# Second norm's gain moved from per-column scales to rows sharing the mix-square buffer, with the projection tail and statistics reordered in `finish`

A Trainium2 kernel in raw Bass, reviewed for correctness before it was run.

## The reference

~~~python
import jax, jax.numpy as jnp
from jax import lax
import numpy as np
D_MODEL = 1024
BATCH = 1
SEQ = 2048
DEPTH = 1
DEC_BATCH = 1
DEC_SEQ = 512
PAST_LEN = 128
N_META = 16
EPS = 1e-6
CONV_WIDTH = 3 * D_MODEL // 8
CONV_HEADS = 6
POOL_GROUPS = 4
POOL_WINDOWS = (2, 4, 8, 16)
POOL_WIDTH = 3 * D_MODEL // 8
POOL_GROUP_DIM = POOL_WIDTH // POOL_GROUPS
FOURIER_HEADS = 4
FOURIER_WIDTH = D_MODEL - CONV_WIDTH - POOL_WIDTH
FOURIER_HEAD_DIM = FOURIER_WIDTH // FOURIER_HEADS
MIX_WIDTH = CONV_WIDTH + POOL_WIDTH + FOURIER_WIDTH
IN_WIDTH = 3 * CONV_WIDTH + POOL_WIDTH + FOURIER_WIDTH
D_FF = -(-8 * D_MODEL // (3 * 256)) * 256
kernel_name = "hymba_conv_pool_fourier_encoder"
def _rms(x):
    xf = x.astype(jnp.float32)
    return xf * lax.rsqrt(jnp.mean(xf * xf, axis=-1, keepdims=True) + EPS)
def _rmsnorm(x, g):
    return (_rms(x) * g.astype(jnp.float32)).astype(x.dtype)
def _short_conv(u, w):
    up = jnp.pad(u, ((0, 0), (1, 1), (0, 0)))
    return up[:, :-2] * w[0] + up[:, 1:-1] * w[1] + up[:, 2:] * w[2]
def _centred_mean_minus_self(u, window):
    L = u.shape[1]
    left = window // 2
    right = window - 1 - left
    uf = u.astype(jnp.float32)
    cs = jnp.pad(jnp.cumsum(uf, axis=1), ((0, 0), (1, 0), (0, 0)))
    csp = jnp.pad(cs, ((0, 0), (left, right), (0, 0)), mode="edge")
    hi = csp[:, left + right + 1:left + right + 1 + L]
    lo = csp[:, :L]
    pos = jnp.arange(L)
    cnt = (jnp.minimum(pos + right, L - 1) - jnp.maximum(pos - left, 0) + 1).astype(jnp.float32)
    return ((hi - lo) / cnt[None, :, None] - uf).astype(u.dtype)
def _multiscale_pool(u, pool_w, pool_scale):
    outs = []
    for gi, win in enumerate(POOL_WINDOWS):
        ug = u[..., gi * POOL_GROUP_DIM:(gi + 1) * POOL_GROUP_DIM]
        outs.append(_centred_mean_minus_self(ug, win) @ pool_w[gi])
    return jnp.concatenate(outs, axis=-1) * pool_scale
def _fourier(u):
    B_, L, _ = u.shape
    uh = u.astype(jnp.float32).reshape(B_, L, FOURIER_HEADS, FOURIER_HEAD_DIM).transpose(0, 2, 1, 3)
    f = jnp.fft.fft2(uh, axes=(-2, -1), norm="ortho").real
    return f.transpose(0, 2, 1, 3).reshape(B_, L, FOURIER_WIDTH).astype(u.dtype)
def _layer(h, norm1_g, w_in, conv_w, pool_w, pool_scale, mix_g, w_out, norm2_g, w_gate_up, w_down):
    u = _rmsnorm(h, norm1_g)
    z = u @ w_in
    c0 = CONV_WIDTH
    xa, gb, gc = z[..., :c0], z[..., c0:2 * c0], z[..., 2 * c0:3 * c0]
    xp = z[..., 3 * c0:3 * c0 + POOL_WIDTH]
    xf = z[..., 3 * c0 + POOL_WIDTH:]
    a = gb * _short_conv(gc * xa, conv_w)
    p = _multiscale_pool(xp, pool_w, pool_scale)
    f = _fourier(xf)
    mix = jnp.concatenate([_rms(a), _rms(p), _rms(f)], axis=-1) * mix_g.astype(jnp.float32)
    h = h + mix.astype(h.dtype) @ w_out
    v = _rmsnorm(h, norm2_g)
    gu = v @ w_gate_up
    gate, up = gu[..., :D_FF], gu[..., D_FF:]
    return h + (jax.nn.silu(gate) * up) @ w_down
def _trunk(x, meta_tokens, norm1_g, w_in, conv_w, pool_w, pool_scale, mix_g, w_out, norm2_g, w_gate_up, w_down, final_g):
    B_ = x.shape[0]
    meta = jnp.broadcast_to(meta_tokens.astype(x.dtype)[None], (B_, N_META, D_MODEL))
    h = jnp.concatenate([meta, x], axis=1)
    for l in range(DEPTH):
        h = _layer(h, norm1_g[l], w_in[l], conv_w[l], pool_w[l], pool_scale[l], mix_g[l],
                   w_out[l], norm2_g[l], w_gate_up[l], w_down[l])
    return _rmsnorm(h, final_g)[:, N_META:]
def setup_inputs(seed: int = 0) -> dict:
    key = jax.random.key(seed)
    ks = jax.random.split(key, 16)
    f32 = jnp.float32
    nrm = lambda k, shape, s: jax.random.normal(k, shape, f32) * s
    return {
        "x_prompt": nrm(ks[0], (BATCH, SEQ, D_MODEL), 1.0),
        "x_sample": nrm(ks[1], (DEC_BATCH, DEC_SEQ, D_MODEL), 1.0),
        "meta_tokens": nrm(ks[2], (N_META, D_MODEL), 1.0),
        "norm1_g": 1.0 + nrm(ks[3], (DEPTH, D_MODEL), 0.02),
        "w_in": nrm(ks[4], (DEPTH, D_MODEL, IN_WIDTH), D_MODEL ** -0.5),
        "conv_w": nrm(ks[5], (DEPTH, 3, CONV_WIDTH), 3 ** -0.5),
        "pool_w": nrm(ks[6], (DEPTH, POOL_GROUPS, POOL_GROUP_DIM, POOL_GROUP_DIM), POOL_GROUP_DIM ** -0.5),
        "pool_scale": 1.0 + nrm(ks[7], (DEPTH, POOL_WIDTH), 0.1),
        "mix_g": 1.0 + nrm(ks[8], (DEPTH, MIX_WIDTH), 0.02),
        "w_out": nrm(ks[9], (DEPTH, MIX_WIDTH, D_MODEL), MIX_WIDTH ** -0.5),
        "norm2_g": 1.0 + nrm(ks[10], (DEPTH, D_MODEL), 0.02),
        "w_gate_up": nrm(ks[11], (DEPTH, D_MODEL, 2 * D_FF), D_MODEL ** -0.5),
        "w_down": nrm(ks[12], (DEPTH, D_FF, D_MODEL), D_FF ** -0.5),
        "final_g": 1.0 + nrm(ks[13], (D_MODEL,), 0.02),
    }
def reference(x_prompt, x_sample, meta_tokens, norm1_g, w_in, conv_w, pool_w, pool_scale, mix_g,
              w_out, norm2_g, w_gate_up, w_down, final_g):
    y_prompt = _trunk(x_prompt, meta_tokens, norm1_g, w_in, conv_w, pool_w, pool_scale, mix_g,
                      w_out, norm2_g, w_gate_up, w_down, final_g)
    y_sample = _trunk(x_sample, meta_tokens, norm1_g, w_in, conv_w, pool_w, pool_scale, mix_g,
                      w_out, norm2_g, w_gate_up, w_down, final_g)
    return (y_prompt, y_sample)
_drawn_inputs = setup_inputs
def setup_inputs(seed=0):
    import zlib
    import numpy as np
    out = dict(_drawn_inputs(seed))
    spreads = {}
    factors = {'norm1_g': 2.941, 'mix_g': 3.879, 'norm2_g': 5.215, 'final_g': 2.739}
    for name, (base, spread) in spreads.items():
        noise = np.random.default_rng([zlib.crc32(name.encode()), seed]).standard_normal(out[name].shape)
        drawn = base * np.exp(spread * noise) if base else spread * noise
        out[name] = __import__('jax').numpy.asarray(drawn.astype(out[name].dtype))
    for name, factor in factors.items():
        out[name] = (out[name] * factor).astype(out[name].dtype)
    return out
~~~

## The kernel before

This version passed the check below.

Parts that the change does not touch are left out, as marked.

~~~python
from contextlib import ExitStack
import numpy as np
import concourse.bass as bass
from concourse import mybir
from concourse.alu_op_type import AluOpType as ALU
ACT = mybir.ActivationFunctionType
F32 = mybir.dt.float32
F32R = mybir.dt.float32r
P = 128
D = 1024
KD = D // P
META = 16
SEQ, DEC = 2048, 512
L1, L2 = META + SEQ, META + DEC
T = 512
NT = T // P
NB1 = SEQ // T
NBLK = (SEQ + DEC) // T
CONV = 3 * D // 8
GROUP = CONV // 4
FOUR = D - 2 * CONV
HD = FOUR // 4
DFF = -(-8 * D // (3 * 256)) * 256
MF = DFF // P
EPS = 1e-6
NPAN = 3 * CONV // P
KCH = 344
NCH = 3
K2 = L2 // 2
WINDOWS = (2, 4, 8, 16)
UNITS = 4 + MF + MF // 2
# ... lines 32 to 43 left out
def prepare(nc, c, w_hi, w_lo):
    RAW = 3
    with ExitStack() as ctx:
        sb = lambda n, s, d=F32: ctx.enter_context(nc.sbuf_tensor(n + "_sb", s, d))
        sem = lambda n: ctx.enter_context(nc.semaphore(n))
# ... lines 49 to 51 left out
        bank = ctx.enter_context(nc.psum_tensor("fold_bank", [P, 8, 512], F32))
# ... lines 53 to 72 left out
        def _(act):
            for n, j in enumerate(panels):
                act.wait_ge(raw_landed[n % RAW], 16 * (n // RAW + 1))
                act.activation(w_hi[:, j, :, :], raw[:, n % RAW, :].rearrange("p (k n) -> p k n", k=KD),
                               ACT.Copy).then_inc(hi_made, 1)
                if n == 5:
                    for g in range(4):
# ... lines 80 to 85 left out
        def _(dve):
            for n, j in enumerate(panels):
                dve.wait_ge(hi_made, n + 1)
                dve.tensor_tensor(w_lo[:, j, :, :], raw[:, n % RAW, :].rearrange("p (k n) -> p k n", k=KD),
                                  w_hi[:, j, :, :].bitcast(F32), ALU.subtract).then_inc(lo_made, 1)
                if n == 5:
                    for g in range(4):
# ... lines 93 to 107 left out
def project(nc, c, w_hi, w_lo, ident, half, eps):
    HALO = 8
    W = META + T
    ROUNDS = NBLK + 1
    with ExitStack() as ctx:
        sb = lambda n, s, d=F32: ctx.enter_context(nc.sbuf_tensor(n + "_sb", s, d))
        sem = lambda n: ctx.enter_context(nc.semaphore(n))
# ... lines 115 to 134 left out
        bank = ctx.enter_context(nc.psum_tensor("proj_bank", [P, 8, 512], F32))
# ... lines 136 to 147 left out
        ORDER = [q for t in range(3) for q in (t, 6 + t, 3 + t)] + [NPAN + t for t in range(3)]
        READS = {0: "act", 1: "dve", 2: "act"}
# ... lines 150 to 153 left out
        def tile(r, t):
            return 4 * r - 3 + t if not isinstance(r, int) or r else 0
        def rounds(eng, body, flush=None):
            body(0, META, False)
            with eng.Fori(1, NB1 + 1) as r:
# ... lines 159 to 165 left out
        def _(sp):
            for dst, name in ((ident[:, :], "ident"), (g1[:, :], "norm1_rows"), (cw[:, :, :], "conv_cols"),
                              (ps[:, :], "pool_scale_cols"), (icnt[:, :], "inv_counts"),
                              (half[:, :], "minus_half"), (eps[:, :], "eps")):
                sp.dma_start(dst, c[name]).then_inc(consts, 16)
            sp.dma_start(xt[0:META, 0, :], c["meta"]).then_inc(landed[0], 16)
            for s in (*mix_stored, *xf_stored):
# ... lines 173 to 209 left out
        @block.gpsimd
        def _(pool):
            pool.wait_ge(consts, 16 * 7)
            def rms(n, rows, t):
                pool.wait_ge(squared, n + 1)
                pool.tensor_tensor(ms[0:rows, t:t + 1], msq[0:rows, t:t + 1], eps[0:rows, :], ALU.add)\
                    .then_inc(rstd_step, 1)
                pool.wait_ge(rstd_step, n + 1)
                pool.tensor_tensor(rstd[0:rows, t:t + 1], ms[0:rows, t:t + 1], half[0:rows, 0:1], ALU.pow)\
                    .then_inc(rstd_made, 1)
# ... lines 220 to 224 left out
        def _(act):
            act.wait_ge(consts, 16 * 7)
            act.nop().then_inc(xf_read, 1)
            def square(r, t, rows=P):
# ... lines 229 to 234 left out
            def body(r, n, more):
# ... lines 236 to 239 left out
                for t in range(tiles):
                    for h in range(2):
                        act.wait_ge(transposed, 2 * tile(r, t) + h + 1)
                        act.activation(u_hi[:, 4 * h:4 * h + 4, P * t:P * t + rows],
                                       bank[:, 6 + h, :].rearrange("p (k n) -> p k n", k=4)[:, :, 0:rows],
                                       ACT.Copy).then_inc(u_hi_made, 1)
                for i in range(12):
                    q, t = i % 3, i // 3 if i < 9 else i - 9
# ... lines 248 to 262 left out
                    if last and i == 2:
                        act.wait_ge(tail_made, 1)
                    act.activation(dst, bank[:, i % 4, 0:n], ACT.Copy).then_inc(read_act, 1)
                    if more and i in (2, 5, 8, 9):
                        t2 = {2: 0, 5: 1, 8: 2, 9: 3}[i]
                        square(r + 1, t2)
                for t in range(tiles):
# ... lines 270 to 275 left out
                    else:
                        act.wait_ge(xf_stored[s], 16 * (2 * r - 2 + t // 2 + 2))
                    act.activation(xf_st[0:rows, s, :], bank[0:rows, 4 + s, 0:FOUR], ACT.Copy).then_inc(xf_read, 1)
            square(0, 0, META)
            rounds(act, body)
        @block.vector
        def _(dve):
            dve.wait_ge(consts, 16 * 7)
            STEPS = 3 * 3 + 3 * 8
            TAIL_STEPS = 3 + 3 * 4 + 3 * 10 + 3
            def norm(r, t, rows=P):
                dve.wait_ge(rstd_made, tile(r, t) + 1)
                dve.scalar_tensor_tensor(out=xt[0:rows, t, :], in0=xt[0:rows, t, :], scalar=rstd[0:rows, t:t + 1],
                                         in1=g1[0:rows, :], op0=ALU.mult, op1=ALU.mult).then_inc(normed, 1)
            def conv(ch, t, dst, n, out_sem):
                g = lambda d: gated[:, t, HALO + d:HALO + d + n]
                ch.step(dve.tensor_scalar(dst, g(-1), cw[:, t, 0:1], None, ALU.mult))
# ... lines 293 to 305 left out
            def body(r, n, more):
# ... lines 307 to 312 left out
                for t in range(tiles):
                    for h in range(2):
                        dve.wait_ge(u_hi_made, 2 * tile(r, t) + h + 1)
                        dst = u_lo[:, 4 * h:4 * h + 4, P * t:P * t + rows]
                        dve.tensor_tensor(dst, bank[:, 6 + h, :].rearrange("p (k n) -> p k n", k=4)[:, :, 0:rows],
                                          u_hi[:, 4 * h:4 * h + 4, P * t:P * t + rows].bitcast(F32),
                                          ALU.subtract).then_inc(u_lo_made, 1)
                for t in range(3):
                    dve.wait_ge(panel_done, 12 * r + 3 * t + 2)
                    dve.wait_ge(read_act, 9 * r + 2 * t + 1)
                    dve.tensor_tensor(gated[:, t, off:off + n], bank[:, (3 * t + 1) % 4, 0:n], xa[:, 0:n],
                                      ALU.mult).then_inc(gated_made, 1)
                    dve.wait_ge(gated_made, 3 * r + t + 1)
                    if not is_meta:
# ... lines 327 to 395 left out
        def _(pe):
            pe.wait_ge(consts, 16 * 7)
            def body(r, n, more):
                is_meta = isinstance(r, int) and r == 0
# ... lines 400 to 434 left out
def fourier(nc, c):
    TILES = NT * NBLK + 1
    RING = 3
    CH = KCH
    with ExitStack() as ctx:
        sb = lambda n, s, d=F32: ctx.enter_context(nc.sbuf_tensor(n + "_sb", s, d))
        sem = lambda n: ctx.enter_context(nc.semaphore(n))
# ... lines 442 to 455 left out
        bank = ctx.enter_context(nc.psum_tensor("dft_bank", [P, 8, 512], F32))
# ... lines 457 to 466 left out
        PER = len(S1)
        USES = [len(range(s, PER, RING)) for s in range(RING)]
# ... lines 469 to 484 left out
        def _(sp):
# ... lines 486 to 488 left out
            sp.dma_start(xf[0:META, TILES - 1, :], c["xf"][TILES - 1, 0:META, :]).then_inc(xf_landed, 16)
            sp.dma_start(heads[:, :, :], c["head_tables"]).then_inc(consts, 16)
            def step(ch, i, ti, n, seq):
                sp.wait_ge(t_lo_made, freed(ch, i))
# ... lines 493 to 496 left out
                else:
                    src = c["table2"][i, 0:r, :].rearrange("p (a n) -> p a n", a=2)
                    dst = raw[0:r, i % RING, :, 0:n]
                sp.dma_start(dst, src).then_inc(t_landed[i % RING], 16)
            def chunk_end(ch, n, seq):
                sp.wait_ge(f_made, 2 * ch + 3)
                skip = 0 if seq == 0 else META - 1
                k0, r0 = (CH * ch + 1, CH * (0 - ch) + L1 - CH) if seq == 0 else (SEQ + META, SEQ + L2 - n)
                dst = c["mixT"][2 * CONV:D, :].rearrange("(m p) n -> p m n", p=P)
                sp.dma_start(dst[:, :, bass.ds(r0, n)], rev[:, :, 0:n]).then_inc(rev_stored, 16)
                sp.wait_ge(rev_stored, 16 * ch + 16)
                sp.dma_start(dst[:, :, bass.ds(k0, n - skip)], fwd[:, :, skip:n]).then_inc(fwd_stored, 16)
            sp.nop().then_inc(fwd_stored, 16)
            chunks(sp, step, chunk_end)
            sp.wait_ge(fwd_stored, 16 * (NCH + 2))
        @block.scalar
        def _(act):
            for q in range(4):
                act.wait_ge(xf_landed, 16 * 5)
                t = slice(5 * q, 5 * q + 5)
                act.activation(xf_hi[:, t, :], xf[:, t, :], ACT.Copy).then_inc(xf_hi_made, 1)
            act.activation(xf_hi[0:META, TILES - 1, :], xf[0:META, TILES - 1, :], ACT.Copy).then_inc(xf_hi_made, 1)
            act.wait_ge(consts, 16)
            act.activation(b_hi[:, :, :], heads[:, :, :], ACT.Copy).then_inc(xf_hi_made, 1)
            def step(ch, i, ti, n, seq):
                s, r = i % RING, rows_of(ti)
                act.wait_ge(t_landed[s], 16 * (USES[s] * ch + i // RING + 1))
                act.wait_ge(t_used, freed(ch, i))
                act.activation(t_hi[0:r, s, :, 0:n], raw[0:r, s, :, 0:n], ACT.Copy).then_inc(t_hi_made, 1)
            def chunk_end(ch, n, seq):
                act.wait_ge(t_used, (PER * ch + PER if seq == 0 else PER * NCH + len(S2)) + RING)
                for q in range(4):
                    act.activation(pq_hi[:, q, 0:n], bank[:, q, 0:n], ACT.Copy).then_inc(pq_hi_made, 1)
                act.wait_ge(f_made, 2 * ch + 1)
                for m in range(2):
                    act.wait_ge(head_done, 4 * ch + 2 * m + 2)
                    act.activation(odd[:, m, 0:n], bank[:, 6 + m, 0:n], ACT.Copy).then_inc(odd_made, 1)
            chunks(act, step, chunk_end)
        @block.vector
        def _(dve):
# ... lines 537 to 545 left out
            dve.tensor_tensor(xf_lo[0:META, TILES - 1, :], xf[0:META, TILES - 1, :],
                              xf_hi[0:META, TILES - 1, :].bitcast(F32), ALU.subtract).then_inc(xf_lo_made, 1)
            dve.wait_ge(xf_hi_made, 6)
            dve.tensor_tensor(b_lo[:, :, :], heads[:, :, :], b_hi[:, :, :].bitcast(F32), ALU.subtract)\
                .then_inc(xf_lo_made, 1)
            def step(ch, i, ti, n, seq):
                s, r = i % RING, rows_of(ti)
                dve.wait_ge(t_hi_made, PER * ch + i + 1)
                dve.tensor_tensor(t_lo[0:r, s, :, 0:n], raw[0:r, s, :, 0:n], t_hi[0:r, s, :, 0:n].bitcast(F32),
                                  ALU.subtract).then_inc(t_lo_made, 1)
            def chunk_end(ch, n, seq):
                for q in range(4):
                    dve.wait_ge(pq_hi_made, 4 * ch + q + 1)
                    dve.tensor_tensor(pq_lo[:, q, 0:n], bank[:, q, 0:n], pq_hi[:, q, 0:n].bitcast(F32),
                                      ALU.subtract).then_inc(pq_lo_made, 1)
                dve.wait_ge(fwd_stored, 16 * ch + 16)
                for m in range(2):
# ... lines 563 to 591 left out
def finish(nc, c, ident, half, eps):
    BANKS = (4, 5, 6, 7, 0, 1, 2, 3)
    RING = 4
    G0, D0 = KD, KD + 2 * MF
    PER = D0 + MF
    GROUP_OF = (0, 0, 0, 1, 1, 1, 2, 2)
    FIRST, LAST = (0, 3, 6), (2, 5, 7)
    assert G0 % RING == 0 and D0 % RING == 0
    FIRST_TURN = (*range(1, 8), 0)
    USES = [len(range(s, PER, RING)) for s in range(RING)]
    MIX_STEP = {2 + 2 * k: k for k in range(KD)}
    with ExitStack() as ctx:
        sb = lambda n, s, d=F32: ctx.enter_context(nc.sbuf_tensor(n + "_sb", s, d))
        sem = lambda n: ctx.enter_context(nc.semaphore(n))
        w_raw = sb("w_raw", [P, RING, D])
        w_hi = sb("w_panel_hi", [P, RING, D], F32R)
        w_lo = sb("w_panel_lo", [P, RING, D], F32R)
        v_hi = sb("v_hi", [P, KD, T], F32R)
        v_lo = sb("v_lo", [P, KD, T], F32R)
        a_hi = sb("act_hi", [P, MF, T], F32R)
        a_lo = sb("act_lo", [P, MF, T], F32R)
        h = sb("h", [P, NT, D])
        stage = sb("stage", [P, 2, D])
        mx = sb("mix_raw", [P, 2, T])
        g2 = sb("norm2_cols", [P, KD])
        squares = sb("mix_squares", [P, 3, T])
        ms_now = sb("mix_mean_sq", [P, 12])
        width = sb("group_means", [P, 3])
        gf = sb("final_rows", [P, D])
        mg = sb("mix_g_cols", [P, KD])
        rs_now = sb("rs_now", [P, 12])
        msq = sb("h_mean_sq", [P, NT])
        ms = sb("h_ms", [P, NT])
        rstd = sb("h_rstd", [P, NT])
        bank = ctx.enter_context(nc.psum_tensor("fin_bank", [P, 8, 512], F32))
        consts = sem("fin_consts")
        w_landed = [sem(f"w_landed{i}") for i in range(RING)]
        w_hi_made, w_lo_made, w_used = sem("w_hi_made"), sem("w_lo_made"), sem("w_used")
        h_landed = [sem(f"h_landed{i}") for i in range(NT)]
        m_landed = [sem(f"mix_landed{i}") for i in range(2)]
        m_hi_made, m_lo_made, squares_step, m_used = sem("m_hi_made"), sem("m_lo_made"), sem("squares_step"), sem("m_used")
        stat_done, ms_made, rs_made = sem("stat_done"), sem("mix_ms_made"), sem("mix_rs_made")
        proj_done, proj_read = sem("proj_done"), sem("proj_read")
        squared, rstd_step, rstd_made = sem("h_squared"), sem("h_rstd_step"), sem("h_rstd_made")
        v_made, transposed = sem("v_made"), sem("v_transposed")
        v_hi_made, v_lo_made = sem("v_hi_made"), sem("v_lo_made")
        silu_made, glu_made = sem("silu_made"), sem("glu_made")
        a_hi_made, a_lo_made = sem("a_hi_made"), sem("a_lo_made")
        down_done, down_read, y_made = sem("down_done"), sem("down_read"), sem("y_made")
        y_stored = [sem(f"y_stored{i}") for i in range(2)]
        block = ctx.enter_context(nc.Block())
# ... lines 643 to 650 left out
        START = (2, 3, 0, 1)
        def order(q):
            return START.index(q) if isinstance(q, int) and q < RING else q
        def freed_raw(b, q):
            if isinstance(q, int) and RING <= q < 2 * RING:
                return PER * b + order(q - RING) + 1 + RING
            return freed(b, q)
        def stream(b, q, more, split):
            if q + RING < PER:
                split(b, q + RING, (q + RING) % RING)
            elif more:
                n = START[q + RING - PER]
                split(b + 1, n, n)
        @block.sync
        def _(sp):
            for dst, name in ((g2[:, :], "norm2_cols"), (gf[:, :], "final_rows"), (mg[:, :], "mix_g_cols"),
                              (width[:, :], "group_means")):
                sp.dma_start(dst, c[name]).then_inc(consts, 16)
            def mix_load(b, k):
                sp.wait_ge(m_used, KD * b + k + 1)
                sp.dma_start(mx[:, k % 2, :], c["mixT"][P * k:P * k + P, bass.ds(T * b + META, T)])\
                    .then_inc(m_landed[k % 2], 16)
            def h_load(b, t):
                sp.dma_start(h[:, t, :], c["x"][bass.ds(T * b + P * t, P), :]).then_inc(h_landed[t], 16)
            def panel(b, q, s):
                sp.wait_ge(w_lo_made, freed_raw(b, q))
                sp.dma_start(w_raw[:, s, :], c["w_panels"][bass.ds(q, 1), :, :].rearrange("a p n -> p (a n)"))\
                    .then_inc(w_landed[s], 16)
            def body(b, more):
                for q in range(RING, KD):
                    stream(b, q, more, panel)
                with sp.Fori(0, MF // 2) as i:
                    for s in range(RING):
                        panel(b, RING * i + G0 + RING + s, s)
                for q in range(D0, PER):
                    stream(b, q, more, panel)
                    if more and q - D0 in MIX_STEP:
                        mix_load(b + 1, MIX_STEP[q - D0])
                if more:
# ... lines 690 to 706 left out
                stream(0, q, True, panel)
            for t in range(NT):
                h_load(0, t)
            blocks(sp, body)
            for s in y_stored:
                sp.wait_ge(s, 16 * (1 + 2 * NBLK))
        @block.gpsimd
        def _(pool):
            pool.nop().then_inc(m_used, 2)
            pool.wait_ge(consts, 64)
            def mix_square(b, k):
                g, raw = GROUP_OF[k], mx[:, k % 2, :]
                step = KD * b + k
                pool.wait_ge(m_lo_made, KD * b + k + 3)
                if k in FIRST:
                    if k == 0 and not (isinstance(b, int) and b == 0):
                        pool.wait_ge(stat_done, b)
                    pool.tensor_tensor(squares[:, g, :], raw, raw, ALU.mult).then_inc(m_used, 1)
                else:
                    pool.tensor_tensor(raw, raw, raw, ALU.mult).then_inc(squares_step, 1)
                    pool.wait_ge(squares_step, (KD - 3) * b + k - g)
                    pool.wait_ge(m_used, KD * b + k + 2)
                    pool.tensor_tensor(squares[:, g, :], squares[:, g, :], raw, ALU.add).then_inc(m_used, 1)
            def group_rstd(b):
                pool.wait_ge(ms_made, b + 1)
                pool.tensor_tensor(rs_now[:, :], ms_now[:, :], half[:, 0:12], ALU.pow).then_inc(rs_made, 1)
            def tile_rstd(b, n):
                t = n % NT
                pool.wait_ge(squared, 2 * NT * b + n + 1)
                pool.tensor_tensor(ms[:, t:t + 1], msq[:, t:t + 1], eps[:, :], ALU.add).then_inc(rstd_step, 1)
                pool.wait_ge(rstd_step, 2 * NT * b + n + 1)
                pool.tensor_tensor(rstd[:, t:t + 1], ms[:, t:t + 1], half[:, 0:1], ALU.pow).then_inc(rstd_made, 1)
            def body(b, more):
                for t in range(NT):
# ... lines 741 to 744 left out
                    group_rstd(b + 1)
                for t in range(NT):
                    tile_rstd(b, NT + t)
            for k in range(KD):
                mix_square(0, k)
            group_rstd(0)
            blocks(pool, body)
        @block.scalar
        def _(act):
            act.wait_ge(consts, 64)
            def mix_split(b, k):
                act.wait_ge(m_landed[k % 2], 16 * (KD // 2 * b + k // 2 + 1))
                act.activation(v_hi[:, k, :], mx[:, k % 2, :], ACT.Copy, scale=mg[:, k:k + 1]).then_inc(m_hi_made, 1)
            def split(b, q, s, turn=None):
                act.wait_ge(w_landed[s], 16 * (USES[s] * b + (q // RING + 1 if turn is None else turn + 1)))
                act.wait_ge(w_used, freed(b, q))
                act.activation(w_hi[:, s, :], w_raw[:, s, :], ACT.Copy).then_inc(w_hi_made, 1)
            def square(t, out):
                act.activation(out, h[:, t, :], ACT.Square, scale=D ** -0.5, accum_out=msq[:, t:t + 1])\
                    .then_inc(squared, 1)
            def v_split(b, t):
                for k in range(KD):
                    act.wait_ge(transposed, 2 * NT * b + 2 * t + k // 4 + 1)
                    ins = act.activation(v_hi[:, k, P * t:P * t + P],
                                         bank[:, BANKS[2 * t + k // 4], P * (k % 4):P * (k % 4) + P],
                                         ACT.Copy, scale=g2[:, k:k + 1])
                    if k % 4 == 3:
                        ins.then_inc(v_hi_made, 1)
            def body(b, more):
                for q in range(KD - 2):
                    stream(b, q, more, split)
                for t in range(NT):
                    act.wait_ge(proj_read, 24 * b + 16 + 2 * t + 2)
                    act.wait_ge(squared, 2 * NT * b + t)
                    square(t, mx.rearrange("p s n -> p (s n)"))
                for t in range(NT):
                    v_split(b, t)
                for q in (KD - 2, KD - 1):
                    stream(b, q, more, split)
                with act.Fori(0, MF // 2) as i:
                    for p in range(2):
                        act.wait_ge(w_used, PER * b + RING * i + 2 * p + G0 + 1 + RING)
                        act.wait_ge(a_lo_made, MF * b + 2 * i + p + 1)
                        act.activation(stage[:, p, 0:T], bank[:, 2 * p, :], ACT.Silu).then_inc(silu_made, 1)
                        for s in (2 * p, 2 * p + 1):
                            split(b, RING * i + G0 + RING + s, s, i + G0 // RING + 1)
                        act.wait_ge(glu_made, MF * b + 2 * i + p + 3)
                        act.activation(a_hi[:, bass.ds(2 * i + p, 1), :].rearrange("p a n -> p (a n)"),
                                       stage[:, p, 0:T], ACT.Copy).then_inc(a_hi_made, 1)
                for q in range(D0, PER - 1):
                    stream(b, q, more, split)
# ... lines 796 to 808 left out
                mix_split(0, k)
            blocks(act, body)
        @block.vector
        def _(dve):
            dve.nop().then_inc(w_lo_made, RING)
            dve.nop().then_inc(m_lo_made, 2)
            dve.nop().then_inc(glu_made, 2)
            dve.nop().then_inc(a_lo_made, 2)
            dve.nop().then_inc(down_read, 8)
            dve.wait_ge(consts, 64)
            def mix_split(b, k):
                dve.wait_ge(m_hi_made, KD * b + k + 1)
                dve.scalar_tensor_tensor(out=v_lo[:, k, :], in0=mx[:, k % 2, :], scalar=mg[:, k:k + 1],
                                         in1=v_hi[:, k, :].bitcast(F32), op0=ALU.mult, op1=ALU.subtract)\
                    .then_inc(m_lo_made, 1)
            def split(b, q, s):
                dve.wait_ge(w_hi_made, PER * b + order(q) + 1)
                dve.tensor_tensor(w_lo[:, s, :], w_raw[:, s, :], w_hi[:, s, :].bitcast(F32), ALU.subtract)\
                    .then_inc(w_lo_made, 1)
            def proj_add(b, g, j):
# ... lines 829 to 836 left out
                else:
                    dve.wait_ge(proj_read, 24 * b + 8 * g - 8 + j + 1)
                dve.scalar_tensor_tensor(out=part, in0=bank[:, BANKS[j], :], scalar=rs_now[:, 4 * g + t:4 * g + t + 1],
                                         in1=part, op0=ALU.mult, op1=ALU.add).then_inc(proj_read, 1)
            def v_norm(b, t):
                dve.wait_ge(rstd_made, 2 * NT * b + t + 1)
                if t < 2:
                    dve.wait_ge(y_stored[t], 16 * (2 * b + 1))
                else:
                    dve.wait_ge(transposed, 2 * NT * b + 2 * t - 2)
                dve.tensor_scalar(stage[:, t % 2, :], h[:, t, :], rstd[:, t:t + 1], None, ALU.mult)\
                    .then_inc(v_made, 1)
            def v_split(b, t):
                for k in range(KD):
                    dve.wait_ge(v_hi_made, 2 * NT * b + 2 * t + k // 4 + 1)
                    tk = slice(P * t, P * t + P)
                    ins = dve.scalar_tensor_tensor(
                        out=v_lo[:, k, tk], in0=bank[:, BANKS[2 * t + k // 4], P * (k % 4):P * (k % 4) + P],
                        scalar=g2[:, k:k + 1], in1=v_hi[:, k, tk].bitcast(F32), op0=ALU.mult, op1=ALU.subtract)
                    if k % 4 == 3:
                        ins.then_inc(v_lo_made, 1)
            def mix_means(b):
                dve.wait_ge(stat_done, b + 1)
                dve.tensor_scalar(ms_now[:, :], bank[:, BANKS[0], 0:12], EPS, None, ALU.add).then_inc(ms_made, 1)
            def y_norm(b, t):
                dve.wait_ge(rstd_made, 2 * NT * b + NT + t + 1)
                dve.scalar_tensor_tensor(out=stage[:, t % 2, :], in0=h[:, t, :], scalar=rstd[:, t:t + 1],
                                         in1=gf[:, :], op0=ALU.mult, op1=ALU.mult).then_inc(y_made, 1)
            def body(b, more):
                dve.wait_ge(rs_made, b + 1)
                for q in range(KD - 2):
                    if q in LAST[:2]:
                        for j in range(8):
                            proj_add(b, GROUP_OF[q], j)
                    stream(b, q, more, split)
                proj_tile = lambda t: [proj_add(b, 2, j) for j in (2 * t, 2 * t + 1)]
                proj_tile(0)
                proj_tile(1)
                v_norm(b, 0)
                proj_tile(2)
                v_norm(b, 1)
                proj_tile(3)
                v_norm(b, 2)
                v_split(b, 0)
                v_norm(b, 3)
                v_split(b, 1)
                v_split(b, 2)
                v_split(b, 3)
                for q in (KD - 2, KD - 1):
                    stream(b, q, more, split)
                with dve.Fori(0, MF // 2) as i:
                    for p in range(2):
                        m = 2 * i + p
                        split(b, RING * i + G0 + RING + 2 * p, 2 * p)
# ... lines 891 to 903 left out
                for t in range(NT):
                    for j in (2 * t, 2 * t + 1):
                        if j < 7:
                            dve.wait_ge(down_done, 7 * b + j + 1)
                        else:
                            dve.wait_ge(w_used, PER * b + PER + RING)
                        part = h[:, t, 512 * (j % 2):512 * (j % 2) + 512]
                        dve.tensor_tensor(part, bank[:, BANKS[j], :], part, ALU.add).then_inc(down_read, 1)
                    if t and not more:
                        y_norm(b, t - 1)
                if more:
                    stream(b, PER - 1, more, split)
                    mix_means(b + 1)
                    for t in range(NT - 1):
                        y_norm(b, t)
                y_norm(b, NT - 1)
            mix_split(0, 0)
            for q in START:
                split(0, q, q)
            for k in range(1, KD):
                mix_split(0, k)
            mix_means(0)
            blocks(dve, body)
        @block.tensor
        def _(pe):
            pe.nop().then_inc(w_used, RING)
            def product(b, q, src, k, j, first, last):
                t, n, s = j // 2, j % 2, q % RING
                return split_product(pe, bank[:, BANKS[j], :], [x[:, k, P * t:P * t + P] for x in src],
                                     [w[:, s, 512 * n:512 * n + 512] for w in (w_hi, w_lo)], first, last)
            def statistics(b):
                pe.wait_ge(down_read, 8 * b + 1)
                pe.wait_ge(m_used, KD * b + KD + 2)
                for g in range(3):
                    for t in range(NT):
                        ins = pe.matmul(bank[:, BANKS[0], 4 * g + t:4 * g + t + 1], squares[:, g, P * t:P * t + P],
                                        width[:, g:g + 1], start=(g == 0 and t == 0), stop=True,
                                        skip_group_check=True)
                ins.then_inc(stat_done, 1)
            def body(b, more):
                statistics(b)
                for k in range(KD - 2):
                    g = GROUP_OF[k]
                    pe.wait_ge(m_lo_made, KD * b + k + 3)
                    pe.wait_ge(w_lo_made, PER * b + (max(order(k), 2) if k < 1 else k) + 1 + RING)
                    for j in FIRST_TURN if k == 0 else range(8):
                        if k == 0:
                            pe.wait_ge(down_read, 8 * b + j + 1)
                            if j == 0:
# ... lines 953 to 960 left out
                pe.wait_ge(w_lo_made, PER * b + KD + RING)
                for j in range(8):
                    pe.wait_ge(proj_read, 24 * b + 8 + j + 1)
                    for k in (KD - 2, KD - 1):
                        ins = product(b, k, (v_hi, v_lo), k, j, k == KD - 2, k == KD - 1)
                        if j == 7:
                            ins.then_inc(w_used, 1)
                    if j < 7:
                        ins.then_inc(proj_done, 1)
                for t in range(NT):
                    pe.wait_ge(v_made, NT * b + t + 1)
                    for g in range(2):
                        for k in range(4):
                            ins = pe.transpose(bank[:, BANKS[2 * t + g], P * k:P * k + P],
                                               stage[:, t % 2, (4 * g + k) * P:(4 * g + k + 1) * P], ident[:, :])
                        ins.then_inc(transposed, 1)
                with pe.Fori(0, MF // 2) as i:
                    pe.wait_ge(v_lo_made, 2 * NT * (b + 1))
                    for p in range(2):
                        pe.wait_ge(glu_made, MF * b + 2 * i + p + 1)
                        for s in (2 * p, 2 * p + 1):
                            pe.wait_ge(w_lo_made, PER * b + RING * i + G0 + s + 1 + RING)
                            for k in range(KD):
                                ins = split_product(pe, bank[:, s, :],
                                                    [w[:, s, P * k:P * k + P] for w in (w_hi, w_lo)],
                                                    (v_hi[:, k, :], v_lo[:, k, :]), k == 0, k == KD - 1)
                            ins.then_inc(w_used, 1)
                for k in range(MF):
                    pe.wait_ge(a_lo_made, MF * b + k + 3)
                    pe.wait_ge(w_lo_made, PER * b + D0 + k + 1 + RING)
                    for j in range(8):
                        if k == 0 and BANKS[j] < 4:
                            pe.wait_ge(glu_made, MF * b + MF + 1 + BANKS[j] // 2)
                        ins = product(b, D0 + k, (a_hi, a_lo), k, j, k == 0, k == MF - 1)
                        if k == MF - 1 and j < 7:
# ... lines 996 to 998 left out
def build(nc, c):
    with ExitStack() as ctx:
        ident = ctx.enter_context(nc.sbuf_tensor("ident_sb", [P, P], F32))
        half = ctx.enter_context(nc.sbuf_tensor("minus_half_sb", [P, 12], F32))
        eps = ctx.enter_context(nc.sbuf_tensor("eps_sb", [P, 1], F32))
        with nc.sbuf_tensor("w_in_hi", [P, NPAN + 5, KD, P], F32R) as w_hi, \
                nc.sbuf_tensor("w_in_lo", [P, NPAN + 5, KD, P], F32R) as w_lo:
# ... lines 1006 to 1012 left out
def constants():
    k = {"ident": np.eye(P, dtype=np.float32), "minus_half": np.full((P, 12), -0.5, np.float32),
         "group_means": np.tile(np.float32([1 / CONV, 1 / CONV, 1 / FOUR]), (P, 1)), "eps": np.full((P, 1), EPS, np.float32)}
# ... lines 1016 to 1034 left out
def kernel(x_prompt, x_sample, meta_tokens, norm1_g, w_in, conv_w, pool_w, pool_scale, mix_g, w_out, norm2_g,
           w_gate_up, w_down, final_g):
    import concourse.bacc as bacc
    from concourse.bass_utils import run_bass_kernel_spmd
    asc = np.ascontiguousarray
    x_prompt, x_sample, w_in, w_out, w_gu, w_down = (
        np.asarray(a) for a in (x_prompt, x_sample, w_in[0], w_out[0], w_gate_up[0], w_down[0]))
    arrays = constants()
    arrays["x"] = np.concatenate([x_prompt[0], x_sample[0]])
    arrays["meta"] = np.asarray(meta_tokens)
    for name, g in (("norm1_rows", norm1_g[0]), ("final_rows", final_g)):
        arrays[name] = asc(np.broadcast_to(np.asarray(g), (P, D)))
    def column_panels(w):
        return asc(w.reshape(KD, P, -1, P).transpose(2, 1, 0, 3)).reshape(-1, P, D)
    arrays["norm2_cols"] = asc(np.asarray(norm2_g[0]).reshape(KD, P).T)
    four = column_panels(w_in[:, 3 * CONV + CONV:])
    arrays["w_in_panels"] = np.concatenate([column_panels(w_in[:, 0:3 * CONV]), four])
    arrays["w_pool_T"] = asc(w_in[:, 3 * CONV:4 * CONV].T).reshape(4, GROUP, D)
    arrays["pool_w"] = asc(np.asarray(pool_w[0]))
    arrays["conv_cols"] = asc(np.asarray(conv_w[0]).reshape(3, 3, P).transpose(2, 1, 0))
    def pool_order(a):
        return a.reshape(4, 3, 32, -1).transpose(1, 0, 2, 3).reshape(CONV, -1)
    def mixed(a):
        a = np.asarray(a).reshape(D, -1)
        return np.concatenate([a[0:CONV], pool_order(a[CONV:2 * CONV]), a[2 * CONV:]])
    arrays["pool_scale_cols"] = asc(pool_order(np.asarray(pool_scale[0])).reshape(3, P).T)
    arrays["mix_g_cols"] = asc(mixed(mix_g[0]).reshape(KD, P).T)
# ... lines 1062 to 1066 left out
    c = {n: nc.dram_tensor(n, list(a.shape), F32, kind="ExternalInput").ap() for n, a in arrays.items()}
    c["mixT"] = nc.dram_tensor("mixT", [D, META + SEQ + DEC], F32).ap()
    c["xf"] = nc.dram_tensor("xf", [NT * NBLK + 1, P, FOUR], F32).ap()
    c["out"] = nc.dram_tensor("out", [SEQ + DEC, D], F32, kind="ExternalOutput").ap()
# ... lines 1071 to 1075 left out
~~~

## The change

The gain of the second norm is now applied in `v_norm`, before the transpose, so each `v_split` needs one instruction per PSUM bank instead of one per 128-column block. The gain rows take 4 KiB per partition, so they borrow `squares[:, 0:2, :]` and are reloaded in each block once the group statistics have been read. Tile 0 is transposed and split while the last projection tiles are still running. The next block's mean statistics are read before the last down-projection add, so that the GpSimd power step starts earlier.

~~~diff
--- before.py
+++ after.py
@@ -612,10 +612,10 @@
         a_lo = sb("act_lo", [P, MF, T], F32R)
         h = sb("h", [P, NT, D])
         stage = sb("stage", [P, 2, D])
         mx = sb("mix_raw", [P, 2, T])
-        g2 = sb("norm2_cols", [P, KD])
         squares = sb("mix_squares", [P, 3, T])
+        g2 = squares[:, 0:2, :].rearrange("p a n -> p (a n)")
         ms_now = sb("mix_mean_sq", [P, 12])
         width = sb("group_means", [P, 3])
         gf = sb("final_rows", [P, D])
         mg = sb("mix_g_cols", [P, KD])
@@ -629,8 +629,9 @@
         w_hi_made, w_lo_made, w_used = sem("w_hi_made"), sem("w_lo_made"), sem("w_used")
         h_landed = [sem(f"h_landed{i}") for i in range(NT)]
         m_landed = [sem(f"mix_landed{i}") for i in range(2)]
         m_hi_made, m_lo_made, squares_step, m_used = sem("m_hi_made"), sem("m_lo_made"), sem("squares_step"), sem("m_used")
+        g2_landed = sem("g2_landed")
         stat_done, ms_made, rs_made = sem("stat_done"), sem("mix_ms_made"), sem("mix_rs_made")
         proj_done, proj_read = sem("proj_done"), sem("proj_read")
         squared, rstd_step, rstd_made = sem("h_squared"), sem("h_rstd_step"), sem("h_rstd_made")
         v_made, transposed = sem("v_made"), sem("v_transposed")
@@ -662,9 +663,9 @@
                 n = START[q + RING - PER]
                 split(b + 1, n, n)
         @block.sync
         def _(sp):
-            for dst, name in ((g2[:, :], "norm2_cols"), (gf[:, :], "final_rows"), (mg[:, :], "mix_g_cols"),
+            for dst, name in ((gf[:, :], "final_rows"), (mg[:, :], "mix_g_cols"),
                               (width[:, :], "group_means")):
                 sp.dma_start(dst, c[name]).then_inc(consts, 16)
             def mix_load(b, k):
                 sp.wait_ge(m_used, KD * b + k + 1)
@@ -676,8 +677,10 @@
                 sp.wait_ge(w_lo_made, freed_raw(b, q))
                 sp.dma_start(w_raw[:, s, :], c["w_panels"][bass.ds(q, 1), :, :].rearrange("a p n -> p (a n)"))\
                     .then_inc(w_landed[s], 16)
             def body(b, more):
+                sp.wait_ge(stat_done, b + 1)
+                sp.dma_start(g2, c["norm2_rows"]).then_inc(g2_landed, 16)
                 for q in range(RING, KD):
                     stream(b, q, more, panel)
                 with sp.Fori(0, MF // 2) as i:
                     for s in range(RING):
@@ -712,16 +715,16 @@
                 sp.wait_ge(s, 16 * (1 + 2 * NBLK))
         @block.gpsimd
         def _(pool):
             pool.nop().then_inc(m_used, 2)
-            pool.wait_ge(consts, 64)
+            pool.wait_ge(consts, 48)
             def mix_square(b, k):
                 g, raw = GROUP_OF[k], mx[:, k % 2, :]
                 step = KD * b + k
                 pool.wait_ge(m_lo_made, KD * b + k + 3)
                 if k in FIRST:
                     if k == 0 and not (isinstance(b, int) and b == 0):
-                        pool.wait_ge(stat_done, b)
+                        pool.wait_ge(v_made, NT * b)
                     pool.tensor_tensor(squares[:, g, :], raw, raw, ALU.mult).then_inc(m_used, 1)
                 else:
                     pool.tensor_tensor(raw, raw, raw, ALU.mult).then_inc(squares_step, 1)
                     pool.wait_ge(squares_step, (KD - 3) * b + k - g)
@@ -750,9 +753,9 @@
             group_rstd(0)
             blocks(pool, body)
         @block.scalar
         def _(act):
-            act.wait_ge(consts, 64)
+            act.wait_ge(consts, 48)
             def mix_split(b, k):
                 act.wait_ge(m_landed[k % 2], 16 * (KD // 2 * b + k // 2 + 1))
                 act.activation(v_hi[:, k, :], mx[:, k % 2, :], ACT.Copy, scale=mg[:, k:k + 1]).then_inc(m_hi_made, 1)
             def split(b, q, s, turn=None):
@@ -762,23 +765,23 @@
             def square(t, out):
                 act.activation(out, h[:, t, :], ACT.Square, scale=D ** -0.5, accum_out=msq[:, t:t + 1])\
                     .then_inc(squared, 1)
             def v_split(b, t):
-                for k in range(KD):
-                    act.wait_ge(transposed, 2 * NT * b + 2 * t + k // 4 + 1)
-                    ins = act.activation(v_hi[:, k, P * t:P * t + P],
-                                         bank[:, BANKS[2 * t + k // 4], P * (k % 4):P * (k % 4) + P],
-                                         ACT.Copy, scale=g2[:, k:k + 1])
-                    if k % 4 == 3:
-                        ins.then_inc(v_hi_made, 1)
+                for g in range(2):
+                    act.wait_ge(transposed, 2 * NT * b + 2 * t + g + 1)
+                    act.activation(v_hi[:, 4 * g:4 * g + 4, P * t:P * t + P],
+                                   bank[:, BANKS[2 * t + g], :].rearrange("p (k n) -> p k n", k=4), ACT.Copy)\
+                        .then_inc(v_hi_made, 1)
             def body(b, more):
                 for q in range(KD - 2):
                     stream(b, q, more, split)
                 for t in range(NT):
                     act.wait_ge(proj_read, 24 * b + 16 + 2 * t + 2)
                     act.wait_ge(squared, 2 * NT * b + t)
                     square(t, mx.rearrange("p s n -> p (s n)"))
-                for t in range(NT):
+                    if t == 2:
+                        v_split(b, 0)
+                for t in range(1, NT):
                     v_split(b, t)
                 for q in (KD - 2, KD - 1):
                     stream(b, q, more, split)
                 with act.Fori(0, MF // 2) as i:
@@ -814,9 +817,9 @@
             dve.nop().then_inc(m_lo_made, 2)
             dve.nop().then_inc(glu_made, 2)
             dve.nop().then_inc(a_lo_made, 2)
             dve.nop().then_inc(down_read, 8)
-            dve.wait_ge(consts, 64)
+            dve.wait_ge(consts, 48)
             def mix_split(b, k):
                 dve.wait_ge(m_hi_made, KD * b + k + 1)
                 dve.scalar_tensor_tensor(out=v_lo[:, k, :], in0=mx[:, k % 2, :], scalar=mg[:, k:k + 1],
                                          in1=v_hi[:, k, :].bitcast(F32), op0=ALU.mult, op1=ALU.subtract)\
@@ -843,19 +846,18 @@
                 if t < 2:
                     dve.wait_ge(y_stored[t], 16 * (2 * b + 1))
                 else:
                     dve.wait_ge(transposed, 2 * NT * b + 2 * t - 2)
-                dve.tensor_scalar(stage[:, t % 2, :], h[:, t, :], rstd[:, t:t + 1], None, ALU.mult)\
-                    .then_inc(v_made, 1)
+                if t == 0:
+                    dve.wait_ge(g2_landed, 16 * b + 16)
+                dve.scalar_tensor_tensor(out=stage[:, t % 2, :], in0=h[:, t, :], scalar=rstd[:, t:t + 1], in1=g2,
+                                         op0=ALU.mult, op1=ALU.mult).then_inc(v_made, 1)
             def v_split(b, t):
-                for k in range(KD):
-                    dve.wait_ge(v_hi_made, 2 * NT * b + 2 * t + k // 4 + 1)
-                    tk = slice(P * t, P * t + P)
-                    ins = dve.scalar_tensor_tensor(
-                        out=v_lo[:, k, tk], in0=bank[:, BANKS[2 * t + k // 4], P * (k % 4):P * (k % 4) + P],
-                        scalar=g2[:, k:k + 1], in1=v_hi[:, k, tk].bitcast(F32), op0=ALU.mult, op1=ALU.subtract)
-                    if k % 4 == 3:
-                        ins.then_inc(v_lo_made, 1)
+                for g in range(2):
+                    dve.wait_ge(v_hi_made, 2 * NT * b + 2 * t + g + 1)
+                    part = lambda v: v[:, 4 * g:4 * g + 4, P * t:P * t + P]
+                    dve.tensor_tensor(part(v_lo), bank[:, BANKS[2 * t + g], :].rearrange("p (k n) -> p k n", k=4),
+                                      part(v_hi).bitcast(F32), ALU.subtract).then_inc(v_lo_made, 1)
             def mix_means(b):
                 dve.wait_ge(stat_done, b + 1)
                 dve.tensor_scalar(ms_now[:, :], bank[:, BANKS[0], 0:12], EPS, None, ALU.add).then_inc(ms_made, 1)
             def y_norm(b, t):
@@ -874,11 +876,11 @@
                 proj_tile(1)
                 v_norm(b, 0)
                 proj_tile(2)
                 v_norm(b, 1)
-                proj_tile(3)
                 v_norm(b, 2)
                 v_split(b, 0)
+                proj_tile(3)
                 v_norm(b, 3)
                 v_split(b, 1)
                 v_split(b, 2)
                 v_split(b, 3)
@@ -910,11 +912,12 @@
                         part = h[:, t, 512 * (j % 2):512 * (j % 2) + 512]
                         dve.tensor_tensor(part, bank[:, BANKS[j], :], part, ALU.add).then_inc(down_read, 1)
                     if t and not more:
                         y_norm(b, t - 1)
+                    if t == 2 and more:
+                        mix_means(b + 1)
                 if more:
                     stream(b, PER - 1, more, split)
-                    mix_means(b + 1)
                     for t in range(NT - 1):
                         y_norm(b, t)
                 y_norm(b, NT - 1)
             mix_split(0, 0)
@@ -939,8 +942,15 @@
                         ins = pe.matmul(bank[:, BANKS[0], 4 * g + t:4 * g + t + 1], squares[:, g, P * t:P * t + P],
                                         width[:, g:g + 1], start=(g == 0 and t == 0), stop=True,
                                         skip_group_check=True)
                 ins.then_inc(stat_done, 1)
+            def transpose(b, t):
+                pe.wait_ge(v_made, NT * b + t + 1)
+                for g in range(2):
+                    for k in range(4):
+                        ins = pe.transpose(bank[:, BANKS[2 * t + g], P * k:P * k + P],
+                                           stage[:, t % 2, (4 * g + k) * P:(4 * g + k + 1) * P], ident[:, :])
+                    ins.then_inc(transposed, 1)
             def body(b, more):
                 statistics(b)
                 for k in range(KD - 2):
                     g = GROUP_OF[k]
@@ -966,15 +976,12 @@
                         if j == 7:
                             ins.then_inc(w_used, 1)
                     if j < 7:
                         ins.then_inc(proj_done, 1)
-                for t in range(NT):
-                    pe.wait_ge(v_made, NT * b + t + 1)
-                    for g in range(2):
-                        for k in range(4):
-                            ins = pe.transpose(bank[:, BANKS[2 * t + g], P * k:P * k + P],
-                                               stage[:, t % 2, (4 * g + k) * P:(4 * g + k + 1) * P], ident[:, :])
-                        ins.then_inc(transposed, 1)
+                    if j == 5:
+                        transpose(b, 0)
+                for t in range(1, NT):
+                    transpose(b, t)
                 with pe.Fori(0, MF // 2) as i:
                     pe.wait_ge(v_lo_made, 2 * NT * (b + 1))
                     for p in range(2):
                         pe.wait_ge(glu_made, MF * b + 2 * i + p + 1)
@@ -1041,13 +1048,12 @@
         np.asarray(a) for a in (x_prompt, x_sample, w_in[0], w_out[0], w_gate_up[0], w_down[0]))
     arrays = constants()
     arrays["x"] = np.concatenate([x_prompt[0], x_sample[0]])
     arrays["meta"] = np.asarray(meta_tokens)
-    for name, g in (("norm1_rows", norm1_g[0]), ("final_rows", final_g)):
+    for name, g in (("norm1_rows", norm1_g[0]), ("norm2_rows", norm2_g[0]), ("final_rows", final_g)):
         arrays[name] = asc(np.broadcast_to(np.asarray(g), (P, D)))
     def column_panels(w):
         return asc(w.reshape(KD, P, -1, P).transpose(2, 1, 0, 3)).reshape(-1, P, D)
-    arrays["norm2_cols"] = asc(np.asarray(norm2_g[0]).reshape(KD, P).T)
     four = column_panels(w_in[:, 3 * CONV + CONV:])
     arrays["w_in_panels"] = np.concatenate([column_panels(w_in[:, 0:3 * CONV]), four])
     arrays["w_pool_T"] = asc(w_in[:, 3 * CONV:4 * CONV].T).reshape(4, GROUP, D)
     arrays["pool_w"] = asc(np.asarray(pool_w[0]))
~~~

## The check

The check is the build for the chip, then a run in the instruction-level simulator with its race detector on. The run must end, and the outputs must be finite and agree with the reference within bounds. The ways it can end:

A. it passes
B. a data race: two accesses to the same memory (SBUF, PSUM or DRAM) that nothing orders, a PSUM bank conflict among them
C. a semaphore race: a wait that different increments can meet, or an increment or clear that is not ordered with a wait and can change what the wait sees
D. deadlock or hang: instructions wait on each other for ever, whether the build finds the cycle, the simulator stops, or the run times out
E. NaN or inf turns up in an output or on the way
F. wrong values: finite, but they differ from the reference by more than the check allows
G. a read of memory that was never written or still holds another tile's data, or an access out of bounds
H. the build refuses the kernel: no space, an operand or instruction that the hardware rules do not allow, or a check of the builder such as low-precision accumulation
I. the chip stops the program with an error

## The review, before the run

**Shared buffer `g2` / `squares` (highest risk).**
- Each block has four accesses: Pool writes the squares, PE reads them in `statistics(b)`, the DMA overwrites slots 0 and 1, and DVE reads the rows in four `v_norm` calls.
- Pool to PE is ordered by `m_used >= KD*b+KD+2`. PE to DMA is ordered by `sp.wait_ge(stat_done, b + 1)`.
- DMA to DVE is ordered by `g2_landed >= 16*b+16`, with exactly 16 added per body.
- DVE to the next Pool write is ordered by `v_made >= NT*b`, which is all four reads of block b-1.
- Slot 2 lost its direct `stat_done` wait. It is still covered, because `v_made` follows `g2_landed`, which follows SP's `stat_done` wait.
- Slot 1 is first written at k=3, behind the k=0 wait on the same engine.

**SP blocking at the top of its body.**
- `statistics(b)` needs `down_read >= 8b+1` and the eight mix squares of block b.
- For b>0 those mix loads are issued in the previous body, at steps 2 to 16 of the down phase. For b=0 they belong to the prologue. SP is not waiting for work it has yet to issue.

**Early transpose of tile 0.**
- PE issues it after j=5 and waits for `v_made >= 4b+1`. DVE reaches `v_norm(0)` after `proj_tile(0)` and `proj_tile(1)`, which need only j=0..3.
- `v_norm(2)` needs `transposed >= 8b+2`, which that early transpose supplies, and `rstd` of tile 2, which follows `proj_tile(2)` (j=4,5).
- ACT's `v_split(b, 0)` precedes `square(3)`, and DVE's precedes `proj_tile(3)`. Neither depends on the later item, so there is no cycle.
- Tile 0 lands in banks 4 and 5, already read by `proj_tile(0)`: `v_made` follows `rstd_made`, `squared` and `proj_read >= 24b+18`. The j=6,7 products write banks 2 and 3.

**`v_hi` / `v_lo` overwritten while the projection runs (least trusted place).**
- `v_split(b, 0)` writes columns 0:128 of all eight k. PE may still be reading k=6,7 for j=6,7, but those use `t = j // 2 = 3`, columns 384:512.
- Columns 0:128 were last read by j=0,1, before the transpose that ACT waits for. The bytes are disjoint. Only a detector that compared bounding ranges of strided accesses would object.
- Tiles 1 to 3 are split after transposes issued behind every product.

**Stage slots.** Tiles 0 and 1 wait for `y_stored`. Tile 2 waits for `transposed` 8b+2 and tile 3 for 8b+4, so PE has finished reading each slot.

**Counts.** `v_hi_made`, `v_lo_made` and `transposed` each still rise by 2 per tile, 8 per block, matching `2*NT*b` and PE's `v_lo_made >= 2*NT*(b+1)`. `proj_done` and `w_used` keep their order. `consts` now has three DMAs, and Pool, ACT and DVE all wait for 48.

**`mix_means` moved up.**
- It waits for `stat_done` after adds j=0..5. PE reaches `statistics(b+1)` with only the first add done, and every mix split comes earlier in DVE order, so there is no cycle.
- It reads bank 4. The next group takes that bank last through `FIRST_TURN`. The j==0 guard is hidden, but in the old order `mix_means` followed every down add and the last split, so that guard must rest on `ms_made` or something later.
- `rs_now` and `ms_now` have no readers left from the current block by then.

**PSUM sharing.** DVE's `v_split` reads a bank only after ACT's increment for that bank. ACT moves on to another bank, and PE's gate phase waits for all splits.

**Shapes, rules, numerics.**
- `g2` is a contiguous [128, 1024] fp32 view, matching `norm2_rows`. The 3-D ACT and DVE forms copy those already used in `project`. `v_norm` has the same operand form as `y_norm`.
- The gain is applied once, before the split, and `h` itself stays unscaled for the residual. Hi and lo still come from the same fp32 PSUM value.
- No unwritten memory is read, since `g2` is read only after `g2_landed`.

Chances: A 89%, B 5%, C 1%, D 2%, E 0.5%, F 1%, G 0.5%, H 0.5%, I 0.5%.

Forecast: A.

## The result

The version failed with a data race.

~~~text
RaceCondition: Single-core race (core 0)
READ(w_panel_hi_sb) without proper synchronization with prior op WRITE(w_panel_hi_sb) which is Activation instruction #411, but this READ is only synchronized with Activation instructions through #408.
Prior Instruction I-4807 : ACT Activation wait:S[w_used]>=R[Activation_tmp_4804] out=[dt.float32r@w_panel_hi_sb_set+1024:[[4096, 128], [1, 1024]]] in=[dt.float32@w_raw_sb_set+1024:[[4096, 128], [1, 1024]], 0, 1, 0] func=ActivationFunctionType.Copy  update:S[w_hi_made]++1
Current Instruction I-5879 :  PE Matmult wait:S[w_lo_made]>=R[PE_tmp_5876] out=[dt.float32@fin_bank_set+2048:[[4096, 128], [1, 512]]] in=[dt.float32r@w_panel_hi_sb_set+1024:[[4096, 128], [1, 512]], dt.float32r@v_hi_sb_set+512:[[4096, 128], [1, 128]]] start_tensor_calc=False stop_tensor_calc=False tile_size=(128, 128) tile_position=(0, 0) 
~~~

## The repair

A later version passed the same check. Against the failing version:

~~~diff
--- before.py
+++ after.py
@@ -949,19 +949,19 @@
                     for k in range(4):
                         ins = pe.transpose(bank[:, BANKS[2 * t + g], P * k:P * k + P],
                                            stage[:, t % 2, (4 * g + k) * P:(4 * g + k + 1) * P], ident[:, :])
                     ins.then_inc(transposed, 1)
             def body(b, more):
                 statistics(b)
                 for k in range(KD - 2):
                     g = GROUP_OF[k]
                     pe.wait_ge(m_lo_made, KD * b + k + 3)
-                    pe.wait_ge(w_lo_made, PER * b + (max(order(k), 2) if k < 1 else k) + 1 + RING)
+                    pe.wait_ge(w_lo_made, PER * b + max(order(k), k) + 1 + RING)
                     for j in FIRST_TURN if k == 0 else range(8):
                         if k == 0:
                             pe.wait_ge(down_read, 8 * b + j + 1)
                             if j == 0:
                                 pe.wait_ge(ms_made, b + 1)
                         elif k in FIRST:
                             pe.wait_ge(proj_read, 24 * b + 8 * g - 8 + j + 1)
                         ins = product(b, k, (v_hi, v_lo), k, j, k in FIRST, k in LAST)
                         if k in LAST and j < 7:
~~~

## Why

**The fault.** PE's explicit wait for projection panel 1 is too small. An indirect guard made up the difference until the change moved `mix_means(b + 1)`.

Panels 0 to 3 of a block are split in the order `START = (2, 3, 0, 1)`, so `order(1)` is 3 and panel 1 is made last of the four. `MF` is 22, `D0` is 52 and `PER` is 74. `w_lo_made` starts at `RING`, which is 4, so panel 1 of block b is complete only at 74b + 3 + 1 + 4 = 74b + 8.

PE waits with `pe.wait_ge(w_lo_made, PER * b + (max(order(k), 2) if k < 1 else k) + 1 + RING)`.
- For k=0 this is 74b + 7, which covers panels 2, 3 and 0.
- For k=1 it is 74b + 6, less than PE has already waited for.

The k=1 wait therefore orders nothing new.

**Why the earlier version passed.** At the end of a block, DVE ran `stream(b, PER - 1, more, split)` and then `mix_means(b + 1)`. With q = 73 that stream takes `START[3]`, which is 1, so it splits panel 1 of the next block. PE's k=0 pass ends on j=0, because `FIRST_TURN` puts 0 last. There it waits `pe.wait_ge(ms_made, b + 1)`, a line printed in the repair's context. DVE raised `ms_made` after the panel 1 split, so this wait also carried panel 1.

The change moves `mix_means(b + 1)` under `if t == 2 and more:`, ahead of the last adds and of the panel 1 split. `ms_made` then says nothing about panel 1. The largest `down_read` wait, at j=7, does not cover it either, because DVE makes that add before `stream`. Block 0 stays safe: its prologue runs all four `START` splits before `mix_means(0)`.

**How the message arises.** The PE matmul reads `w_panel_hi_sb` at +1024, which is slot 1. It reads `v_hi_sb` at +512, which is k=1 with t=0, and writes `fin_bank` at +2048, which is bank 4, or `BANKS[0]`. It is the first product of k=1, j=0, and it carries the short `w_lo_made` wait. The prior write is an ACT copy into the same slot. Nothing orders the two, since PE's knowledge of ACT reaches only #408 and the write is #411. `w_lo` slot 1 is exposed in the same way, but the checker stopped at the hi half.

**The repair.** It changes one expression, to `max(order(k), k)`. For k=0, 2, 3, 4 and 5 the value is unchanged. For k=1 it becomes 3, so PE waits for 74b + 8. DVE reaches that count only after its own `w_hi_made` wait in `split`, so both halves of panel 1 are ordered before the read. This is a cure, not a silencing: the consumer now waits on the semaphore of the data it reads.

The other parts of the change stayed in the passing version. These include the shared `g2` buffer, the early transpose of tile 0, the whole-bank splits and the moved `mix_means`. None of them needed alteration.

**Not settled.** The message does not name the trip, and it does not say which ACT instruction #408 is. Putting `mix_means` back behind the stream would presumably also restore the old cover; within the new version that was not run.

## On a chip

It could do harm: the Trainium skill's architecture overview says the engines run in parallel, that only semaphores order them, and that unsynchronised access to shared memory is a real hazard. By the code, slot 1 last held panel 73 of the down projection, so PE could multiply with old or half-written weights and add wrong values to the projection without any error. Whether the timing on a chip would actually lose the race was not run.

## The review in hindsight

The review came within one question of the fault. On the moved `mix_means` it wrote: "in the old order `mix_means` followed every down add and the last split, so that guard must rest on `ms_made` or something later." It used this to close the bank 4 suspicion. It never asked what else had relied on `ms_made` coming after "the last split".

The bullet showed that the move took a panel split out from under `ms_made`. The next step was to find which panel, and whether its reader waits for it directly. The "Counts" paragraph worked through `v_hi_made`, `transposed` and `consts`, but for the weights it said only that "`proj_done` and `w_used` keep their order". The projection's `w_lo_made` wait was never evaluated.

The printed lines were enough to find the short wait. `START`, `order`, `stream(b, PER - 1, more, split)` and PE's wait give 74b + 6 waited for at k=1 against 74b + 8 needed. The `ms_made` wait itself was among the lines left out, but the shortfall shows without it. The earlier version has the same shortfall and passed, so that a hidden wait covered panel 1 had to be inferred.

The "least trusted place", the early overwrite of `v_hi` and `v_lo`, was not reported as a fault, and the repaired version keeps it unchanged.

## What to carry to other kernels

When an instruction that raises a semaphore moves earlier on its engine, list every operation it has moved past. For each one, find what waits on the result, because a wait on the moved semaphore may have been covering them all. Then evaluate the reader's own wait with numbers, above all where items are produced in a permuted order: on a semaphore that only counts up, a wait target that falls from one step to the next on the same engine, here 74b + 7 and then 74b + 6, orders nothing new.
